# A change to a kernel

A Trainium2 kernel in raw Bass. Each change is traced through the code before it is run; then its result is given, and at the end why.

## The inputs

From the reference program:

~~~python
D_MODEL = 1024
BATCH = 1
SEQ = 256
DEPTH = 1
RET_WIDTH = D_MODEL
RET_HEADS = 8
RET_HEAD_DIM = RET_WIDTH // RET_HEADS
RET_CHUNK = 128
ROPE_BASE = 10000.0
LRU_WIDTH = D_MODEL
LRU_BLOCKS = 8
LRU_BLOCK_DIM = LRU_WIDTH // LRU_BLOCKS
LRU_C = 8.0
CONV_WIDTH = 4
MIX_WIDTH = RET_WIDTH + LRU_WIDTH
IN_SPLITS = (RET_WIDTH, 2 * RET_WIDTH, 3 * RET_WIDTH, 4 * RET_WIDTH, 4 * RET_WIDTH + LRU_WIDTH)
IN_WIDTH = 4 * RET_WIDTH + 2 * LRU_WIDTH
NORM_EPS = 1e-6
DEPTH_2 = 2
CTX_LEN = 256
GRID_W = 64
N_BRANCH = 3
BRANCH_W = D_MODEL // 2
HEAD_DIM = 64
ML_HEADS = 4
ML_HEAD_DIM = BRANCH_W // ML_HEADS
ML_CHUNK = 64
GQA_HEADS = BRANCH_W // HEAD_DIM
GQA_KV_HEADS = 2
GQA_GROUP = GQA_HEADS // GQA_KV_HEADS
NA_HEADS = BRANCH_W // HEAD_DIM
NA_WIN_R = 8
NA_WIN_C = 16
Q_BLOCK = 128
ROPE_THETA = 10000.0
FFN_DIM = ((8 * D_MODEL // 3 + 127) // 128) * 128
CONV_K = 3
EPS = 1e-6
IN_SPLITS_2 = tuple(sum(IN_SIZES[:i + 1]) for i in range(len(IN_SIZES) - 1))
def setup_inputs(seed=0):
    out = dict(first_inputs(seed))
    for name, value in second_inputs(seed + 1).items():
        if name != "x":
            out[name + "_2"] = value
    return out
def setup_inputs(seed=0):
    import zlib
    import numpy as np
    out = dict(_drawn_inputs(seed))
    spreads = {}
    factors = {'conv_b': 2.829,
     'gate_a_b': 34.225,
     'gate_x_b': 23.445,
     'g_post_ffn_2': 2.762,
     'g_ml_out_2': 3.097,
     'g_q_2': 8.0,
     'g_k_2': 8.0,
     'na_rpb_2': 25.557,
     'conv_b_2': 5.458}
    for name, (base, spread) in spreads.items():
        noise = np.random.default_rng([zlib.crc32(name.encode()), seed]).standard_normal(out[name].shape)
        drawn = base * np.exp(spread * noise) if base else spread * noise
        out[name] = jnp.asarray(drawn.astype(out[name].dtype))
    for name, factor in factors.items():
        out[name] = (out[name] * factor).astype(out[name].dtype)
    return out
~~~

## The kernel

This version passes the check below. Parts that the changes do not touch are left out, as marked.

~~~python
from contextlib import ExitStack
import numpy as np
import concourse.bass as bass
from concourse import mybir
F32 = mybir.dt.float32
F32R = mybir.dt.float32r
ACT = mybir.ActivationFunctionType
ALU = mybir.AluOpType
AX = mybir.AxisListType
P = 128
D = 1024
KD = D // P
T = 256
NT = T // P
TT = 2 * T
COLS = 512
KP = 2
RING = 4
# ... lines 19 to 23 left out
FIRST_MODS, APART = 16, 6
EARLY_MODS = FIRST_MODS + APART
BOTH_MODS = 2 * KD
EPS = 1e-6
HEADS = 8
MH = 4
AH = 8
# ... lines 31 to 33 left out
FB = FF // P
GRID = 64
WIN = 16
LAYERS = 2
# ... lines 38 to 72 left out
def stream():
# ... lines 74 to 77 left out
    for l in range(LAYERS):
        out += chunk("w_in_2", l, 0, 9)
        out += chunk("w_in_2", l, 9, 11) + chunk("w_branch", l, 0, 2, BW // P)
        for b in (1, 2):
            for half in range(2):
                out += chunk("w_in_2", l, 9 + 2 * b + half, 10 + 2 * b + half)
                out += chunk("w_branch", l, 2 * b + half, 2 * b + half + 1, BW // P)
        out += chunk("w_out_2", l, 0, 2)
        out += chunk("w_up", l, 0, FB // 2)
        out += chunk("w_down", l, 0, 2, FB)
    return out
def piece(name, l, c):
    return stream().index((name, l, c, 0))
# ... lines 91 to 97 stand in the diff
FIRST_UP = stream().index(("w_up", 0, 0, 0))
def mod_after():
    at = [5, 6, 7, 9, 12, 15, 18, 21, 24, 27, 30, 34, 37, 40, 42, 44]
# ... lines 101 to 120 left out
    before = (EARLY_MODS - slot + EARLY_SLOTS - 1) // EARLY_SLOTS
    return slot, before + n // MOD_SLOTS + 1, j - MOD_SLOTS if n >= MOD_SLOTS else slot + EARLY_SLOTS * (before - 1)
def build(nc, wst, mods_in, c_in, x_in, ctx_in, vec_in, tab_in, rot_in, decay_in, gatew_in, rowg_in, gout_in, bias_in, out, plan,
# ... lines 124 to 127 left out
    def sb(name, shape, at, dt=F32):
        return nc.alloc_sbuf_tensor_at(name, shape, dt, offset=base + int(at))
    resid = [sb("resid_c", [P, NT, D], 0), sb("resid_x", [P, NT, D], 8 * KB)]
# ... lines 131 to 133 left out
    w_hi = sb("w_hi", [P, RING, KP, COLS], 64 * KB, F32R)
    w_lo = sb("w_lo", [P, RING, KP, COLS], 80 * KB, F32R)
    R = 96 * KB
    C = R + 88.0625 * KB
    decay = sb("decay", [P, HEADS, T], 0)
    xT_hi = sb("xT_hi", [P, KD, T], 16 * KB, F32R)
    xT_lo = sb("xT_lo", [P, KD, T], 24 * KB, F32R)
# ... lines 141 to 149 left out
    sg = sb("sg", [P, NT, D], R + 56 * KB)
    glT = sb("glT", [P, HEADS, T], R + 73 * KB)
    rot = sb("rot", [P, 2, T], R + 81 * KB)
    rot_tmp = sb("rot_tmp", [P, 2, T], R + 83 * KB)
    sT = sb("sT", [P, 2, 3 * P], R + 85 * KB)
    xn1 = sb("xn1", [P, NT, D], R + 32 * KB)
# ... lines 156 to 158 left out
    S = R
# ... lines 160 to 193 left out
    at = [C]
# ... lines 195 to 202 left out
    modT = small("modT", [P, LAYERS, 48, 2])
# ... lines 204 to 209 left out
    gcol = small("gcol", [P, KD, 2])
    zero = small("zero", [P, 1])
    ss = small("ss", [P, 64])
    rs = small("rs", [P, 64])
    att = small("att", [P, 4, 4])
    eps = small("eps", [P, 1])
# ... lines 216 to 263 left out
    def shared(l, which):
        return l == 0 and which == "ffn"
    def halved(l, which):
        return l > 0 or which == "ffn"
    def ntmp_pair(l, which, gi, p):
        w = len(groups(l, which)[gi]) * P
        tmp = ntmp_low if l and which == "mix" else ptmp
        return tmp[:, p, 0:2 * w].rearrange("p (k t) -> p k t", k=2)
# ... lines 272 to 277 stand in the diff
        half = slice(h % 2 * HD, h % 2 * HD + HD)
        if kind == "ga":
            return (gqT_lo if lo else gqT_hi)[half, h // 2, cols]
        return nqT_lo[h // 2][half, cols] if lo else nqT_hi[half, h // 2, cols]
    def k_of(kind, lo, h, n):
        half = slice(h % 2 * HD, h % 2 * HD + HD)
# ... lines 284 to 335 left out
    bank = [es.enter_context(nc.psum_tensor(f"bank{b}", [P, 512], F32)) for b in range(8)]
# ... lines 337 to 339 left out
    hi_ready = es.enter_context(nc.semaphore("hi_ready"))
    lo_ready = es.enter_context(nc.semaphore("lo_ready"))
    piece_used = es.enter_context(nc.semaphore("piece_used"))
# ... lines 343 to 350 left out
    ctx_loaded = es.enter_context(nc.semaphore("ctx_loaded"))
# ... lines 352 to 357 left out
    gain_stored = es.enter_context(nc.semaphore("gain_stored"))
    gain_loaded = es.enter_context(nc.semaphore("gain_loaded"))
    class Counter:
        def __init__(self, name):
            self.name, self.sem, self.n = name, es.enter_context(nc.semaphore(name)), 0
        def next(self, key):
            self.n += 1
            plan[(self.name, key)] = (self.name, self.n)
            return self.sem, 1
        def at(self, key):
            assert planning or (self.name, key) in plan, (self.name, key)
            name, n = plan.get((self.name, key), (self.name, 1))
            return by_name[name], n
# ... lines 371 to 437 left out
    root_ready = Counter("root_ready")
    rows_ready = Counter("rows_ready")
# ... lines 440 to 445 stand in the diff
    right_ready = Counter("right_ready")
    yT_hi_ready = Counter("yT_hi_ready")
    yT_ready = Counter("yT_ready")
    gcol_ready = Counter("gcol_ready")
    stat_ready = Counter("stat_ready")
    zo_ready = Counter("zo_ready")
    eps_ready = Counter("eps_ready")
    signals = (acol_ready, blank_ready, gates_clear, gates_ready, ak_raw, ak_ready, aq_ready, bias_used, conv_done, conv_mid, conv_ready, exp_done,
               fT_hi_ready, fT_ready, ffn_prod, ffn_silu, floor_ready, gate_used, h1_ready, h1_squares, h1_sum, u1_ready, u1_squares, u1_sum, hT_hi_ready, hT_ready,
               hT_tmp_ready, k_ready, lam_ready, lam_scaled, log_ready, lru_a, lru_clamped, lru_e2, lru_gated, lru_hi,
# ... lines 456 to 462 stand in the diff
    turn = {"rot": 0, "acc": 0, "gemm": 0, "side": 0, "ret": 0, "score": 0, "turned": 0, "out": 0}
    pools = {"rot": [0, 1, 2, 3, 4, 5], "acc": [6, 7], "gemm": [0, 1, 2, 3], "side": [4, 5], "ret": [4, 5, 6, 7],
             "score": [4, 5], "turned": [6], "out": [7]}
    fills = [0] * 8
    pieces = [0]
    def take(pe, key, pool="rot"):
        b = pools[pool][turn[pool] % len(pools[pool])]
        turn[pool] += 1
        if uses[b]:
            pe.wait_ge(bank_drained[b], uses[b])
        uses[b] += 1
        plan[("bank", key)] = b, uses[b]
        return bank[b]
# ... lines 476 to 479 left out
    def filled(key):
        b = plan[("bank", key)][0]
        fills[b] += 1
        plan[("filled", key)] = ("bank", b, fills[b], pieces[0])
        return bank_filled[b], 1
    def psum(key):
        return bank[plan.get(("bank", key), (0, 1))[0]]
# ... lines 487 to 489 left out
    def drained_at(key):
        b, n = plan.get(("bank", key), (0, 1))
        return bank_drained[b], n
    def ffn_lag(l):
        last = l == LAYERS - 1
# ... lines 495 to 509 left out
        def next(self):
            return self.tell(self.chain, self.chain.n)
        def tell(self, counter, key):
            inc = counter.next(key)
            self.at = counter.name, counter.n
            return inc
# ... lines 516 to 519 left out
        def last(self):
            return by_name[self.at[0]], self.at[1]
        def mark(self, counter, key):
            plan[(counter.name, key)] = self.at
    A, W = Steps("act_chain"), Steps("dve_chain")
    with nc.Block() as block:
        @block.sync
        def _(sp):
            sp.dma_start(resid[1][:, 1, :], x_in[:, 1, :]).then_inc(x_loaded[1], 16)
            sp.dma_start(tab[:, 0:P], tab_in[:, 0:P]).then_inc(ident_loaded, 16)
            sp.dma_start(vec[:], vec_in).then_inc(vec_loaded, 16)
            def store_gain(l, which):
# ... lines 532 to 541 stand in the diff
                dst = gain_mix if which == "mix" else gain_ffn
                for c in range(2 if l == 0 else 1):
                    row = gain_rows[gain_index(l, which), c, :, :].rearrange("k p -> (k p)").unsqueeze(0)
# ... lines 545 to 553 stand in the diff
            for p in range(NPIECES):
                s = p % RING
                if p >= RING:
                    sp.wait_ge(lo_ready, p - RING + 1)
                sp.dma_start(w_raw[:, s, :], wst[p]).then_inc(raw_loaded[s], 16)
                if p in store_at:
                    store_gain(*store_at[p])
                if p in load_at:
                    load_gain(*load_at[p])
                if p == RING:
                    sp.dma_start(c_rows[:], c_in).then_inc(c_loaded, 16)
                if p == RING + 2:
                    sp.dma_start(rot[:], rot_in).then_inc(rot_loaded, 16)
                    sp.dma_start(tab[:, P:NTAB], tab_in[:, P:NTAB]).then_inc(tab_loaded, 16)
                if p == 2 * RING - 1:
                    sp.dma_start(gatew[:], gatew_in).then_inc(gatew_loaded, 16)
# ... lines 570 to 579 left out
        def _(pe):
            def gemm(banks, tiles, x_hi, x_lo, weights_stationary, beside=None, inputs=None,
# ... lines 582 to 589 left out
                for some, of in order:
                    for p in some:
# ... lines 592 to 598 left out
                        for key, subs in of:
# ... lines 600 to 614 left out
                            elif p == n - 1 and closes:
                                mm.then_inc(*filled(key))
                                b, count = plan[("filled", key)][1:3]
# ... lines 618 to 622 left out
            def blocks_T(key, n, x, xs):
                nt = xs.stop - xs.start
                per = 512 // nt
                return [((key, g), [(slice(j * nt, (j + 1) * nt), slice((g * per + j) * P, (g * per + j + 1) * P), xs)
                                    for j in range(per)]) for g in range(n // per)]
            def gemm_T(key, xs, x_hi, x_lo, n=4, tiles=KD, **more):
                gemm(blocks_T(key, n, None, xs), tiles, x_hi, x_lo, True, **more)
            def gemm_tok(key, tts, x_hi, x_lo, tiles=KD, cols=COLS, at=0, **more):
                per = 512 // cols
                banks = []
                for g in range(len(tts) // per):
                    banks.append(((key, g), [(slice(j * cols, (j + 1) * cols), slice(at, at + cols),
                                              slice(tts[g * per + j] * P, (tts[g * per + j] + 1) * P)) for j in range(per)]))
                gemm(banks, tiles, x_hi, x_lo, False, **more)
            pe.wait_ge(*blank_ready.at(0))
            for _ in range(WARM):
                pe.matmul(psum(("xT", 0))[:, 0:P], onrm[:, 0, 0:P], onrm[:, 0, 0:P], start=True, stop=True)
# ... lines 640 to 645 stand in the diff
                        mm = pe.transpose(ps[:, j * T + t * P:j * T + (t + 1) * P],
# ... lines 647 to 652 stand in the diff
                ps = take(pe, ("gate", n), "acc")
                pe.matmul(ps[:, 0:T], gatew[:, 0, n, :], xc[:, n, :], start=True, stop=True)
                mm = pe.matmul(ps[:, T:2 * T], gatew[:, 1, n, :], xc[:, n, :], start=True, stop=True)
                mm.then_inc(*filled(("gate", n)))
# ... lines 657 to 660 left out
            def ret_scores(h):
# ... lines 662 to 666 left out
                mm.then_inc(*filled(("rs", h)))
            def ret_out(h):
                pe.wait_ge(*drained_at(("rs", h)))
# ... lines 670 to 681 left out
            def norm_T(l, which, gi, pool="rot"):
# ... lines 683 to 686 left out
                for p in range(KD // 2):
                    if p % 2 == 0 and by_rows(l, which):
                        for t in of:
                            pe.wait_ge(*(right_ready if p else left_ready).at((l, which, t)))
# ... lines 691 to 700 left out
                    mm.then_inc(*filled(("nT", l, which, gi, p)))
                if gi and which == "ffn" and l != LAYERS - 1:
                    turn["rot"] -= KD // 2
            def gemm_by_groups(banks, l, which):
                at = pieces[0]
                n = KD // KP
# ... lines 707 to 713 stand in the diff
                        if gi == 0 and p == (n - 1 if shared(l, which) or late else n // 2):
                            norm_T(l, which, 1)
                        if gi == 0:
                            pieces[0] = at + p + 1
                            pe.wait_ge(hi_ready, at + p + 1)
                        pe.wait_ge(*hT_hi_ready.at((l, which, gi, p)))
                        turns = [(t, banks) for t in range(3)]
                        if shared(l, which) and p == 0:
                            turns = [(t, [bank_]) for bank_ in banks for t in range(3)]
                        for n_turn, (t, some) in enumerate(turns):
                            w, x = passes[t]
                            if n_turn < 3 and gi == 0 and w is w_lo:
                                pe.wait_ge(lo_ready, at + p + 1)
                            if n_turn < 3 and x is hT_lo:
                                pe.wait_ge(*hT_ready.at((l, which, gi, p)))
                            for key, pool_, subs, stationary in some:
# ... lines 730 to 751 left out
                                elif done:
                                    mm.then_inc(*filled(key))
                                    if gi == 0:
                                        b_, count = plan[("filled", key)][1:3]
# ... lines 756 to 792 left out
            def out_last():
                at = pieces[0]
                for t in range(NT):
                    for c in range(2):
                        key = (("out", c), t)
                        for p in range(2):
                            n = at + 2 * c + p
                            pieces[0] = max(pieces[0], n + 1)
                            if t == 0:
                                pe.wait_ge(hi_ready, n + 1)
                                pe.wait_ge(lo_ready, n + 1)
                                pe.wait_ge(*drained_at(("ry", 5 + KP * p)))
# ... lines 805 to 809 left out
                            if t == NT - 1:
                                mm.then_inc(piece_used, 1)
                        if t == NT - 1:
                            plan[("filled", key)] = ("piece", 0, at + 2 * (c + 1), at + 2 * (c + 1))
                        else:
                            mm.then_inc(*filled(key))
                            b, count = plan[("filled", key)][1:3]
# ... lines 817 to 823 stand in the diff
            gemm_T(("in", 3), xs, xT_hi, xT_lo, beside=first_gates)
            first_gates.finish()
            gemm_tok(("in", 4), [0, 1], xT_hi, xT_lo, beside=last_gates)
            last_gates.finish()
            gemm_tok(("in", 5), [0, 1], xT_hi, xT_lo, beside=early)
            for c in (6, 7, 8, 9):
                gemm_T(("in", c), xs, xT_hi, xT_lo, beside=early)
# ... lines 831 to 833 left out
            for c in range(2):
                gemm_tok(("out", c), [0, 1], mix_hi, mix_lo, beside=late, first_k=KD, closes=False,
                         inputs=None if c else lambda p: lru_y.at(KP * p + KP - 1))
            late.finish()
            for c in range(2):
                if c == 1:
                    norm_T(0, "mix", 0, "ret")
                gemm_tok(("out", c), [0, 1], mix_hi, mix_lo, tiles=4, opens=False, closes=False,
                         inputs=None if c else lambda p: drained_at(("ry", KP * p + KP - 1)))
            out_last()
            for l in range(LAYERS):
# ... lines 845 to 877 left out
                def attention(kind, v_, prob):
# ... lines 879 to 883 left out
                    def a_scores(h, t):
                        n, cols = keys(t), slice(t * P, (t + 1) * P)
# ... lines 886 to 931 left out
                gemm_by_groups(first, l, "mix")
# ... lines 933 to 1007 left out
                def merge(b, beside=None):
# ... lines 1009 to 1012 left out
                    for half in range(2):
                        if b:
                            gemm_T(("zg", l, b, half), qs, hT_hi, hT_lo, beside=beside)
                        if half == 0:
                            pe.wait_ge(*yT_ready.at((l, b)))
                        gemm_T(("br", l, b, half), qs, yT_hi, yT_lo, tiles=BW // P, beside=beside)
                def turn_mlstm():
                    pe.wait_ge(*ml_y.at(l))
                    for h in range(MH):
                        ps = take(pe, ("my", l, h), "ret")
                        for t in q_tts:
                            mm = pe.transpose(ps[:, t * P:(t + 1) * P], ptmp[:, t, h * P:(h + 1) * P], ident)
                        mm.then_inc(*filled(("my", l, h)))
                na = Beside(attention("na", nv, nprob), NA_EVERY[l], NA_SKIP[l])
# ... lines 1027 to 1032 stand in the diff
                             within=None if last or c == 0 else lambda: norm_T(0, "ffn", 0),
                             inputs=None if c else lambda p, l=l: merged_ready.at((l, KP * p + KP - 1)))
                if last:
                    norm_T(l, "ffn", 0)
                def turn_up():
                    for t in q_tts:
                        pe.wait_ge(*drained_at((("upt", l), t)))
                    for g in range(2):
# ... lines 1041 to 1045 left out
                        mm.then_inc(*filled((("up", l, 0), g)))
# ... lines 1047 to 1057 left out
                for c in range(2):
                    gemm_tok(("down", l, c), q_tts, fT_hi, fT_lo, tiles=FB, by_bank=c == 1,
                             inputs=None if c else lambda p, l=l: fT_ready.at((l, p)))
        hi_done = [0]
        @block.scalar
        def _(act):
            a = nc.scalar
            def split_hi(upto):
                while hi_done[0] < min(upto, NPIECES):
                    p = hi_done[0]
                    act.wait_ge(raw_loaded[p % RING], 16 * (p // RING + 1))
                    if p >= RING:
                        act.wait_ge(piece_used, p - RING + 1)
                    used = slice(0, USED_COLS[p])
                    a.activation(w_hi[:, p % RING, :, used], w_raw[:, p % RING, :].rearrange("p (k n) -> p k n", k=KP)[:, :, used],
                                 ACT.Copy).then_inc(hi_ready, 1)
                    hi_done[0] += 1
            def ahead(key):
                split_hi(plan.get(("filled", key), (0, 0, 0, 0))[3] + RING - 1)
            act.dma_start(resid[1][:, 0, :], x_in[:, 0, :]).then_inc(x_loaded[0], 16)
            act.wait_ge(*eps_ready.at(0))
            a.activation(rs[:, 60:61], eps[:], ACT.Sqrt).then_inc(*A.next())
            act.wait_ge(x_loaded[0], 16)
            a.activation(xn1[:, 0, :], resid[1][:, 0, :], ACT.Square, accum_out=ss[:, 0:1]).then_inc(*A.next())
# ... lines 1082 to 1087 stand in the diff
                act.wait_ge(*filled_at(("xT", g)))
                ps = psum(("xT", g))
                for j in range(2):
                    k = 2 * g + j
                    a.activation(xT_hi[:, k, :], ps[:, j * T:(j + 1) * T], ACT.Copy, scale=V("norm_in_g", k))\
                        .then_inc(*(A.tell(xT_hi_ready, g) if j else A.next()))
            a.activation(lam[:, 0, :], V("lambda", 0, HEADS), ACT.Abs).then_inc(*A.next())
            act.wait_ge(*A.last())
# ... lines 1096 to 1102 stand in the diff
                for g in range(2):
                    key = (("in", c), g)
                    ahead(key)
                    act.wait_ge(*filled_at(key))
                    for j in range(2):
                        n = 4 * c + 2 * g + j
                        a.activation(xc[:, n, :], psum(key)[:, j * T:(j + 1) * T], ACT.Identity, scale=V("conv_w", 24 + n),
                                     bias=V("conv_b", n)).then_inc(*(A.tell(taps_begun, n // 2) if j else A.next()))
            def lru_gate(n):
# ... lines 1112 to 1114 left out
                a.activation(lru_r[:, n, :], psum(key)[:, 0:T], ACT.Sigmoid, bias=V("gate_a_b", n)).then_inc(*A.next())
                a.activation(lru_i[:, n, :], psum(key)[:, T:2 * T], ACT.Sigmoid, bias=V("gate_x_b", n)).then_inc(*A.drain(key))
# ... lines 1117 to 1204 left out
            for n in range(4, HEADS):
# ... lines 1206 to 1209 left out
            ret_sqrt(5, False)
            split_hi(51)
# ... lines 1212 to 1233 stand in the diff
                a.activation(rows_of(l, which, t)[:, 0:COLS], rows_from(l, which, t)[:, 0:COLS], ACT.Copy, scale=ss[:, 4 + t:5 + t])\
                    .then_inc(*A.tell(left_ready, (l, which, t)))
            def norm_root(l, which, t, junk):
                act.wait_ge(*resid_ready.at((l, which, t)))
                a.activation(junk, resid[t // 2][:, t % 2, :], ACT.Square, accum_out=ss[:, 56 + t:57 + t]).then_inc(*A.next())
                act.wait_ge(*A.last())
                a.activation(rs[:, 56 + t:57 + t], ss[:, 56 + t:57 + t], ACT.Sqrt, scale=1.0 / D, bias=eps[:])\
                    .then_inc(*A.tell(root_ready, (l, which, t)))
            def norm_hi(l, which, gi, p):
                act.wait_ge(*hT_tmp_ready.at((l, which, gi, p)))
                if halved(l, which):
# ... lines 1245 to 1247 left out
                    a.activation(ntmp_pair(l, which, gi, p)[:, 0, :], psum(key)[:, 0:len(of) * P], ACT.Identity,
                                 scale=scol[:, 2 * p, s:s + 1], bias=modT[:, l, 8 * o + 2 * p, s:s + 1]).then_inc(*A.drain(key))
                    act.wait_ge(*A.last())
                a.activation(normed_pair(hT_hi, l, which, gi, p), ntmp_pair(l, which, gi, p), ACT.Copy)\
# ... lines 1252 to 1257 stand in the diff
            norm_hi(0, "mix", 0, 1)
            split_hi(LAST_OUT + 4)
            for p in (2, 3):
                norm_hi(0, "mix", 0, p)
            def out_squares(t, c):
                cols = slice(c * COLS, (c + 1) * COLS)
# ... lines 1264 to 1294 left out
            def output(l, which, w, tts, nxt):
                for c in range(2):
                    for g, t in enumerate(tts):
# ... lines 1298 to 1319 left out
                        if c:
                            act.wait_ge(*post_ms.at((l, which, t)))
                            act.wait_ge(*stat_ready.at((l, which, t)))
                            a.activation(rs[:, 4 + t:5 + t], ss[:, 9 + 2 * t:10 + 2 * t], ACT.Sqrt, scale=1.0 / D,
                                         bias=ss[:, 24 + t:25 + t]).then_inc(*A.tell(post_root, (l, which, t)))
# ... lines 1325 to 1356 left out
            for l in range(LAYERS):
# ... lines 1358 to 1593 left out
                for c in range(FB // 2 + lag):
                    if c < FB // 2:
                        for g in range(4 // per):
# ... lines 1597 to 1601 left out
                            for j in range(per):
                                q = g * per + j
                                blk = 2 * c + q % 2 + (FB if q >= 2 else 0)
                                a.activation(conv[:, q, conv_cols(c)], psum(key)[:, j * nq:(j + 1) * nq], ACT.Identity,
                                             scale=V(f"ffn_w{l}", 2 * FB + blk), bias=V(f"ffn_b{l}", blk))\
# ... lines 1607 to 1621 left out
        def _(dve):
            v = nc.vector
            lo_done = [0]
            def split_lo(upto):
                while lo_done[0] < min(upto, NPIECES):
                    p = lo_done[0]
                    dve.wait_ge(hi_ready, p + 1)
                    used = slice(0, USED_COLS[p])
                    v.tensor_tensor(w_lo[:, p % RING, :, used], w_raw[:, p % RING, :].rearrange("p (k n) -> p k n", k=KP)[:, :, used],
                                    w_hi[:, p % RING, :, used].bitcast(F32), ALU.subtract).then_inc(lo_ready, 1)
                    lo_done[0] += 1
            def ahead(key, more=0):
                split_lo(plan.get(("filled", key), (0, 0, 0, 0))[3] + RING - 1 + more)
# ... lines 1635 to 1637 left out
            v.memset(eps[:], EPS).then_inc(*W.tell(eps_ready, 0))
            dve.wait_ge(x_loaded[1], 16)
# ... lines 1640 to 1654 stand in the diff
                    k = 2 * g + j
                    v.scalar_tensor_tensor(xT_lo[:, k, :], ps[:, j * T:(j + 1) * T], V("norm_in_g", k),
# ... lines 1657 to 1662 stand in the diff
            dve.wait_ge(*W.last())
            v.tensor_tensor(lam[:, 2, :], lam[:, 2, :], lam[:, 3, :], ALU.add).then_inc(*W.next())
# ... lines 1665 to 1668 left out
            def modulations():
                for i, (m, sets) in enumerate(mod_jobs()):
                    l, j = divmod(m, MOD_BLOCKS)
                    split_lo(after[i] - 1)
                    slot, count, _ = mod_place(i)
                    dve.wait_ge(mod_loaded[slot], 16 * count)
                    if i:
                        dve.wait_ge(mod_used, i)
                    for s in sets:
                        w = mod_slot[slot]
                        product = w if s == sets[-1] else junk_of_mod(m)
                        mm = v.scalar_tensor_tensor(product, w, 1.0, c_rows[:, s, :], ALU.mult, ALU.mult,
                                                    accum_out=modT[:, l, j, s:s + 1])
# ... lines 1682 to 1684 left out
            def mod_ops(n):
                for _ in range(n):
                    next(mods, None)
            def mod_bias(l, j0, j1, sets, done):
                dve.wait_ge(mod_used, done)
                b = V(f"b_mod{l}", j0, j1 - j0).unsqueeze(2).to_broadcast([P, j1 - j0, sets])
                v.tensor_tensor(modT[:, l, j0:j1, 0:sets], modT[:, l, j0:j1, 0:sets], b, ALU.add).then_inc(*W.next())
# ... lines 1692 to 1762 left out
            def ret_lo(h):
                ahead(("ry", h))
                dve.wait_ge(*ret_hi.at(h))
                v.tensor_tensor(mix_lo[:, h, :], psum(("ry", h))[:, 0:T], mix_hi[:, h, :].bitcast(F32), ALU.subtract)\
                    .then_inc(*W.drain(("ry", h)))
# ... lines 1768 to 1770 left out
            def lru_input(n):
                ahead(("gate", n))
                dve.wait_ge(*drained_at(("gate", n)))
                v.tensor_tensor(lru_i[:, n, :], lru_i[:, n, :], xc[:, n, :], ALU.mult).then_inc(*W.tell(lru_ix, n))
            def lru_gating(n):
                ahead((("in", 6 + n // 4), n % 4 // 2))
                dve.wait_ge(*drained_at((("in", 6 + n // 4), n % 4 // 2)))
                v.tensor_tensor(xc[:, n, :], xc[:, n, :], glT[:, n, :], ALU.mult).then_inc(*W.tell(lru_gated, n))
            def lru_lo(n):
                dve.wait_ge(*lru_hi.at(n))
                v.tensor_tensor(mix_lo[:, HEADS + n, :], xc[:, n, :], mix_hi[:, HEADS + n, :].bitcast(F32), ALU.subtract)\
# ... lines 1782 to 1784 left out
            def lru_scan(n):
                dve.wait_ge(*W.last())
# ... lines 1787 to 1792 stand in the diff
            for i in range(2):
                conv_pair(i)
                split_lo(8 + i)
            mod_ops(2)
# ... lines 1797 to 1921 left out
            ret_lo(5)
            mod_ops(1)
            split_lo(56)
# ... lines 1925 to 1933 stand in the diff
                dve.wait_ge(*W.last())
                n = 2 if l == 0 or which == "mix" else 1
                v.tensor_scalar(scol[:, :, 0:n], modT[:, l, 8 * (o + 1):8 * (o + 2), 0:n], 1.0, None, ALU.add).then_inc(*W.next())
                dve.wait_ge(*W.last())
                v.tensor_tensor(scol[:, :, 0:n], scol[:, :, 0:n], pre.unsqueeze(2).to_broadcast([P, KD, n]), ALU.mult)\
                    .then_inc(*W.next())
            def post_gains(l, which):
# ... lines 1941 to 1948 stand in the diff
                v.reciprocal(ss[:, 4 + t:5 + t], rs[:, 56 + t:57 + t])\
                    .then_inc(*(W.tell(inv_ready, (l, which, t)) if by_rows(l, which) else W.next()))
                dve.wait_ge(*W.last())
                if not by_rows(l, which):
                    v.tensor_scalar(diag[:, t, :], ident, ss[:, 4 + t:5 + t], None, ALU.mult)\
                        .then_inc(*W.tell(diag_ready, (l, which, t)))
                    return
                v.tensor_scalar(rows_of(l, which, t)[:, COLS:D], rows_from(l, which, t)[:, COLS:D], ss[:, 4 + t:5 + t], None, ALU.mult)\
                    .then_inc(*W.tell(right_ready, (l, which, t)))
# ... lines 1958 to 1982 left out
            def norm_second(l, which):
                for p in range(KD // 2):
                    norm_tmp(l, which, 1, p)
# ... lines 1986 to 1995 stand in the diff
                split_lo(LAST_OUT + 1 + p)
                norm_lo(0, "mix", 0, p)
            split_lo(LAST_OUT + 3)
            norm_tmp(0, "mix", 0, 2)
            split_lo(LAST_OUT + 4)
# ... lines 2001 to 2003 left out
            def out_sum(t, c):
                key, cols = (("out", c), t), slice(c * COLS, (c + 1) * COLS)
# ... lines 2006 to 2045 left out
            for t in range(NT):
                split_lo(LAST_OUT + 9 + t)
                resid_rows(t)
            def post(l, which, w, tts, gains, nxt):
                split_lo(piece("w_out_2" if which == "mix" else "w_down", l, 1) + RING - 1)
                dve.wait_ge(gain_loaded, 16 * gain_loads(l, which))
                if nxt is not None:
# ... lines 2053 to 2059 stand in the diff
                    o = o_of(which, t)
                    v.tensor_scalar(ss[:, 24 + t:25 + t], ss[:, 8 + 2 * t:9 + 2 * t], 1.0 / D, EPS, ALU.mult, ALU.add)\
                        .then_inc(*W.tell(post_ms, (l, which, t)))
                    v.tensor_tensor(o[:, 0:COLS], o[:, 0:COLS], gains[:, t // 2, 0:COLS], ALU.mult).then_inc(*W.next())
                for g, t in enumerate(tts):
# ... lines 2065 to 2099 left out
                    if nxt is None:
                        for half in range(2):
                            cols = slice(half * COLS, (half + 1) * COLS)
# ... lines 2103 to 2564 left out
    cols = np.asarray(cols)
# ... lines 2566 to 2629 left out
    half = HD // 2
# ... lines 2631 to 2641 left out
    rot = np.stack([np.concatenate([np.cos(ang)] * 2), np.concatenate([-np.sin(ang), np.sin(ang)])], axis=1)
# ... lines 2643 to 2653 left out
    c0 = np.clip(p % GRID - WIN // 2, 0, GRID - WIN)[:, None, None]
# ... lines 2655 to 2660 left out
    tab, rot, decay = shape_tables()
# ... lines 2662 to 2688 left out
    plan = {}
# ... lines 2690 to 2694 left out
~~~

## The check

Each version is built for the chip and then run in the instruction-level simulator with its race detector on. The run must end, and the outputs must be finite and agree with the reference within bounds. A version can fail by a data race, a semaphore race, a deadlock, NaN or inf, wrong values, a read of memory that it has not written, or a refusal by the build. The simulator fills memory that was never written with NaN and refuses most reads of bytes that still belong to an earlier tile.

## Change 1, to the kernel above

~~~diff
--- before.py
+++ after.py
@@ -91,7 +91,7 @@
 NPIECES = len(stream())
 USED_COLS = [KV_COLS if name == "w_in_2" and c == 0 else COLS for name, _, c, _ in stream()]
 FIRST_MERGE = stream().index(("w_in_2", 0, 9, 0))
-WARM = 24
+WARM = 22
 LAST_OUT = stream().index(("w_out", 0, 0, KD // 2))
 FIRST_GA = stream().index(("w_in_2", 0, 3, 0))
 FIRST_DOWN = stream().index(("w_down", 0, 0, 0))
@@ -272,6 +272,8 @@
     gain_rows = nc.dram_tensor("gain_rows", (2 * LAYERS, 2, KD, P), F32, kind="Internal").ap()
     def gain_index(l, which):
         return 2 * l + (which == "ffn")
+    def gain_column(l, which):
+        return 1 if l and which == "ffn" else 0
     def gain_loads(l, which):
         return sum(2 if i < 2 else 1 for i in range(gain_index(l, which) + 1))
     def q_of(kind, lo, h, cols):
@@ -440,6 +442,8 @@
     xT_hi_ready = Counter("xT_hi_ready")
     xT_ready = Counter("xT_ready")
     xn_ready = Counter("xn_ready")
+    xn_inv = Counter("xn_inv")
+    xn_left = Counter("xn_left")
     diag_ready = Counter("diag_ready")
     inv_ready = Counter("inv_ready")
     left_ready = Counter("left_ready")
@@ -456,7 +460,7 @@
                lru_ix, lru_mult, lru_y, merged_hi, merged_ready, merged_sum, ml_e, ml_exp, ml_root, ml_ss, ml_w_ready,
                ml_y, mv_ready, c_ready, neg_max, post_ms, post_root, probT_used, qk_hi, square_ready, scaled, swapped, taps_begun, q_ready,
                qk_root, qk_ss, resid_ready, ret_hi, ret_root, ret_var, ret_y, root_ready, rows_ready, xT_hi_ready,
-               xT_ready, xn_ready, diag_ready, inv_ready, left_ready, right_ready, yT_hi_ready, yT_ready, gcol_ready, stat_ready, zo_ready, eps_ready)
+               xT_ready, xn_ready, xn_inv, xn_left, diag_ready, inv_ready, left_ready, right_ready, yT_hi_ready, yT_ready, gcol_ready, stat_ready, zo_ready, eps_ready)
     by_name = {c.name: c.sem for c in signals}
     by_name.update({f"bank_drained{b}": bank_drained[b] for b in range(8)})
     uses = [0] * 8
@@ -532,10 +536,10 @@
                 n = 2 if l == 0 else 1
                 sp.wait_ge(*gcol_ready.at((l, which)))
                 for c in range(n):
-                    sp.dma_start(gain_rows[gain_index(l, which), c, :, :].rearrange("k p -> p k"), gcol[:, :, c], allow_slow_non_contiguous=True)\
+                    sp.dma_start(gain_rows[gain_index(l, which), c, :, :].rearrange("k p -> p k"), gcol[:, :, gain_column(l, which) + c], allow_slow_non_contiguous=True)\
                         .then_inc(gain_stored, 16)
             def load_gain(l, which):
-                sp.wait_ge(gain_stored, 16 * gain_loads(l, which))
+                sp.wait_ge(gain_stored, 16 * gain_loads(l, "ffn" if l else which))
                 if l == 0 and which == "mix":
                     sp.wait_ge(mod_used, APART + 48)
                 sp.wait_ge(*(yT_ready.at((l, 1)) if which == "mix" else fT_ready.at((l, FB // 2 - 1))))
@@ -545,9 +549,9 @@
                     sp.dma_start(dst[:, 1 - c, :], row.to_broadcast([P, D])).then_inc(gain_loaded, 16)
             store_at, load_at = {}, {}
             for l in range(LAYERS):
-                store_at[piece("w_in_2", l, 9)] = l, "mix"
+                store_at[piece("w_in_2", l, 4 if l else 9)] = l, "mix"
                 load_at[piece("w_out_2", 0, 0) + 4 if l == 0 else piece("w_in_2", l, 13) + 4] = l, "mix"
-                store_at[piece("w_up", l, 4)] = l, "ffn"
+                store_at[piece("w_in_2", l, 5) if l else piece("w_up", l, 4)] = l, "ffn"
                 load_at[piece("w_down", l, 0) + 5] = l, "ffn"
             after, jobs = mod_after(), mod_jobs()
             m = 0
@@ -640,6 +644,8 @@
             pe.wait_ge(ident_loaded, 16)
             for g in range(KD // 2):
                 pe.wait_ge(*xn_ready.at(("b1", g // 2)))
+                if g == 0:
+                    pe.wait_ge(*xn_left.at(0))
                 ps = take(pe, ("xT", g))
                 for j in range(2):
                     for t in range(NT):
@@ -647,6 +653,32 @@
                                           xn1[:, t, (2 * g + j) * P:(2 * g + j + 1) * P], ident)
                 mm.then_inc(*filled(("xT", g)))
             xs = slice(0, T)
+            def gemm_first(banks):
+                at, n = pieces[0], KD // KP
+                for p in range(n):
+                    s = (at + p) % RING
+                    pieces[0] = at + p + 1
+                    pe.wait_ge(hi_ready, at + p + 1)
+                    pe.wait_ge(*xT_hi_ready.at(p))
+                    for t, (w, x) in enumerate(((w_hi, xT_hi), (w_hi, xT_lo), (w_lo, xT_hi))):
+                        if t == 1:
+                            pe.wait_ge(*xT_ready.at(p))
+                        if t == 2:
+                            pe.wait_ge(lo_ready, at + p + 1)
+                        for key, subs in banks:
+                            ps = psum(key) if p or t else take(pe, key)
+                            for i, (oc, wc, xcols) in enumerate(subs):
+                                for kk in range(KP):
+                                    k = p * KP + kk
+                                    mm = pe.matmul(ps[:, oc], w[:, s, kk, wc], x[:, k, xcols], start=(k == 0 and t == 0 and i == 0),
+                                                   stop=(k == KD - 1 and t == 2), skip_group_check=True)
+                            if t == 2 and key == banks[-1][0]:
+                                mm.then_inc(piece_used, 1)
+                                plan[("filled", key)] = ("piece", 0, at + n, at + n)
+                            elif t == 2 and p == n - 1:
+                                mm.then_inc(*filled(key))
+                                b, count = plan[("filled", key)][1:3]
+                                plan[("filled", key)] = ("bank", b, count, at + n)
             def gate(n):
                 pe.wait_ge(*conv_ready.at(n))
                 pe.wait_ge(gatew_loaded, 16)
@@ -707,7 +739,7 @@
                 late = l == 0 and which == "mix"
                 held, last_key = {}, banks[-1][0]
                 whole, rest_x, rest_w = (w_hi, hT_hi), (w_hi, hT_lo), (w_lo, hT_hi)
-                passes = (whole, rest_x, rest_w) if l and which == "ffn" else (whole, rest_w, rest_x)
+                passes = (whole, rest_w, rest_x) if l != (which == "ffn") else (whole, rest_x, rest_w)
                 for gi, of in enumerate(groups(l, which)):
                     a, b = of[0] * P, (of[-1] + 1) * P
                     for p in range(n):
@@ -817,7 +849,7 @@
                             plan[("filled", key)] = ("bank", b, count, at + 1)
             early = Beside(retention_early(), RET_EVERY, EARLY_SKIP)
             late = Beside(retention_late(), RET_EVERY // 2, 2 * RET_SKIP)
-            gemm_T(("in", 0), xs, xT_hi, xT_lo, inputs=xT_ready.at)
+            gemm_first(blocks_T(("in", 0), 4, None, xs))
             gemm_T(("in", 1), xs, xT_hi, xT_lo)
             gemm_T(("in", 2), xs, xT_hi, xT_lo)
             first_gates, last_gates = Beside(gates(0, 4), GATE_EVERY), Beside(gates(4, HEADS), GATE_EVERY)
@@ -1027,6 +1059,7 @@
                 merge(0, na)
                 merge(1, na)
                 na.finish()
+                turn["rot"] = 4
                 merge(2)
                 for c in range(2):
                     gemm_tok(("wo", l, c), q_tts, mg_hi, mg_lo, by_bank=c == 1,
@@ -1082,6 +1115,8 @@
             act.wait_ge(*A.last())
             act.wait_ge(*square_ready.at(0))
             a.activation(rs[:, 0:2], ss[:, 0:2], ACT.Sqrt, scale=1.0 / D, bias=eps[:]).then_inc(*A.tell(root_ready, "b1"))
+            act.wait_ge(*xn_inv.at(0))
+            a.activation(xn1[:, 1, 0:COLS], resid[1][:, 1, 0:COLS], ACT.Copy, scale=rs[:, 3:4]).then_inc(*A.tell(xn_left, 0))
             act.wait_ge(vec_loaded, 16)
             for g in range(KD // 2):
                 split_hi(g + 1)
@@ -1096,7 +1131,7 @@
             a.activation(lam[:, 1, :], lam[:, 0, :], ACT.Exp, scale=-1.0).then_inc(*A.next())
             act.wait_ge(*A.last())
             a.activation(lam[:, 2, :], lam[:, 1, :], ACT.Ln, bias=1.0).then_inc(*A.tell(lam_ready, 0))
-            split_hi(RING + 1)
+            split_hi(RING + 2)
             act.wait_ge(c_loaded, 16)
             a.activation(c_rows[:], c_rows[:], ACT.Silu).then_inc(*A.tell(c_ready, 0))
             def lru_in(c):
@@ -1212,22 +1247,21 @@
             tok(11, sg, ACT.Silu)
             split_hi(53)
             ret_sqrt(6, False)
+            act.wait_ge(*drained_at(("rs", HEADS - 1)))
+            act.dma_start(resid[0][:], ctx_in).then_inc(ctx_loaded, 16)
             ret_mix(4)
             split_hi(55)
             ret_mix(5)
             ret_sqrt(7, False)
-            act.wait_ge(*drained_at(("rs", HEADS - 1)))
-            act.dma_start(resid[0][:], ctx_in).then_inc(ctx_loaded, 16)
+            act.wait_ge(ctx_loaded, 16)
+            for t in range(NT):
+                a.activation(xn1[:, t, :], resid[0][:, t, :], ACT.Square, accum_out=ss[:, 56 + t:57 + t]).then_inc(*A.next())
+                act.wait_ge(*A.last())
+                a.activation(rs[:, 56 + t:57 + t], ss[:, 56 + t:57 + t], ACT.Sqrt, scale=1.0 / D, bias=eps[:])\
+                    .then_inc(*A.tell(root_ready, (0, "mix", t)))
             split_hi(56)
             ret_mix(6)
             ret_mix(7)
-            split_hi(LAST_OUT)
-            act.wait_ge(ctx_loaded, 16)
-            for t in range(NT):
-                a.activation(sg[:, t, :], resid[0][:, t, :], ACT.Square, accum_out=ss[:, 56 + t:57 + t]).then_inc(*A.next())
-                act.wait_ge(*A.last())
-                a.activation(rs[:, 56 + t:57 + t], ss[:, 56 + t:57 + t], ACT.Sqrt, scale=1.0 / D, bias=eps[:])\
-                    .then_inc(*A.tell(root_ready, (0, "mix", t)))
             def norm_left(l, which, t):
                 act.wait_ge(*A.last())
                 act.wait_ge(*inv_ready.at((l, which, t)))
@@ -1252,6 +1286,7 @@
                     .then_inc(*A.tell(hT_hi_ready, (l, which, gi, p)))
             for t in range(NT):
                 norm_left(0, "mix", t)
+            split_hi(LAST_OUT)
             split_hi(LAST_OUT + 2)
             norm_hi(0, "mix", 0, 0)
             split_hi(LAST_OUT + 3)
@@ -1640,15 +1675,13 @@
             v.scalar_tensor_tensor(xn1[:, 1, :], resid[1][:, 1, :], 1.0, resid[1][:, 1, :], ALU.mult, ALU.mult,
                                    accum_out=ss[:, 1:2]).then_inc(*W.tell(square_ready, 0))
             dve.wait_ge(*root_ready.at("b1"))
-            v.reciprocal(rs[:, 2:4], rs[:, 0:2]).then_inc(*W.next())
+            v.reciprocal(rs[:, 2:4], rs[:, 0:2]).then_inc(*W.tell(xn_inv, 0))
             dve.wait_ge(*W.last())
-            for half in range(2):
+            for half, t in ((0, 0), (1, 0), (1, 1)):
                 cols = slice(half * COLS, (half + 1) * COLS)
-                for t in range(NT):
-                    v.tensor_scalar(xn1[:, t, cols], resid[1][:, t, cols], rs[:, 2 + t:3 + t], None, ALU.mult)\
-                        .then_inc(*(W.tell(xn_ready, ("b1", half)) if t == NT - 1 else W.next()))
+                v.tensor_scalar(xn1[:, t, cols], resid[1][:, t, cols], rs[:, 2 + t:3 + t], None, ALU.mult)\
+                    .then_inc(*(W.tell(xn_ready, ("b1", half)) if t == half else W.next()))
             for g in range(KD // 2):
-                split_lo(g + 1)
                 dve.wait_ge(*xT_hi_ready.at(g))
                 ps = psum(("xT", g))
                 for j in range(2):
@@ -1657,6 +1690,7 @@
                                            xT_hi[:, k, :].bitcast(F32), ALU.mult, ALU.subtract)\
                         .then_inc(*(W.drain(("xT", g)) if j else W.next()))
                 W.mark(xT_ready, g)
+                split_lo(g + 1)
             split_lo(RING)
             dve.wait_ge(*lam_ready.at(0))
             v.tensor_scalar(lam[:, 3, :], V("lambda", 0, HEADS), -1.0, 0.0, ALU.mult, ALU.max).then_inc(*W.next())
@@ -1787,6 +1821,7 @@
                 dve.wait_ge(*lru_a.at(n))
                 v.tensor_tensor_scan(xc[:, n, :], lru_r[:, n, :], lru_i[:, n, :], 0.0, ALU.mult, ALU.add).then_inc(*W.next())
             split_lo(RING + 1)
+            split_lo(RING + 2)
             dve.wait_ge(*c_ready.at(0))
             mod_ops(2)
             split_lo(6)
@@ -1925,9 +1960,6 @@
             mod_ops(2)
             ret_lo(6)
             mod_ops(1)
-            ret_lo(7)
-            mod_ops(1)
-            mod_bias(0, 0, 16, 2, EARLY_MODS)
             def norm_gains(l, which):
                 o = 0 if which == "mix" else 3
                 pre = V(f"g_pre_{which}{l}", 0, KD)
@@ -1941,8 +1973,8 @@
                 o = 0 if which == "mix" else 3
                 dve.wait_ge(*W.last())
                 g_post = V(f"g_post_{which}{l}", 0, KD)
-                n = 2 if l == 0 else 1
-                v.tensor_tensor(gcol[:, :, 0:n], modT[:, l, 8 * (o + 2):8 * (o + 3), 0:n],
+                n, c0 = 2 if l == 0 else 1, gain_column(l, which)
+                v.tensor_tensor(gcol[:, :, c0:c0 + n], modT[:, l, 8 * (o + 2):8 * (o + 3), 0:n],
                                 g_post.unsqueeze(2).to_broadcast([P, KD, n]), ALU.mult).then_inc(*W.tell(gcol_ready, (l, which)))
             def norm_right(l, which, t):
                 dve.wait_ge(*root_ready.at((l, which, t)))
@@ -1986,10 +2018,13 @@
                     if p:
                         norm_lo(l, which, 1, p - 1)
                 norm_lo(l, which, 1, KD // 2 - 1)
+            for t in range(NT):
+                norm_right(0, "mix", t)
+            ret_lo(7)
+            mod_ops(1)
+            mod_bias(0, 0, 16, 2, EARLY_MODS)
             v.memset(acol[:], 0.0).then_inc(*W.tell(gates_clear, 0))
             norm_gains(0, "mix")
-            for t in range(NT):
-                norm_right(0, "mix", t)
             split_lo(LAST_OUT)
             for p in range(2):
                 norm_tmp(0, "mix", 0, p)
@@ -2053,7 +2088,10 @@
                     if which == "ffn":
                         v.memset(acol[:], 0.0).then_inc(*W.tell(gates_clear, l + 1))
                     norm_gains(*nxt)
-                    post_gains(*nxt)
+                    if nxt != (1, "ffn"):
+                        post_gains(*nxt)
+                    if nxt == (1, "mix"):
+                        post_gains(1, "ffn")
                 for g, t in enumerate(tts):
                     ahead(((w, l, 0), g), g > 0 and which == "mix")
                     dve.wait_ge(*drained_at(((w, l, 0), g)))
~~~

### Trace

1. The hunks, in order.
   - WARM goes from 24 to 22.
   - `gain_column` is new.
   - Counters `xn_inv` and `xn_left` are new and enter `signals`.
   - `store_gain` reads a chosen gcol column, `load_gain` waits on a larger gain_stored, and both layer 1 stores move to w_in_2 chunks 4 and 5.
   - PE waits on `xn_left` and gains `gemm_first`.
   - `passes` flips for one case, and `turn["rot"] = 4` precedes merge(2).
   - ACT writes part of xn1, and one `split_hi` grows to RING + 2.
   - The ctx DMA, squares and roots move up, with junk in xn1 instead of sg. `split_hi(LAST_OUT)` moves down.
   - DVE computes three xn1 parts, and `split_lo(g + 1)` follows xT_lo. `split_lo(RING + 2)` is new.
   - `norm_right` precedes `ret_lo(7)`.
   - `post_gains(1, "ffn")` joins the (1, "mix") point.

2. Is the ACT read of `resid[1][:, 1, 0:COLS]` ordered after its load? ACT itself waits only on x_loaded[0]. DVE waits on x_loaded[1], squares that row and signals `square_ready`, and ACT waits on `square_ready` before the root. The row is therefore present. `scale=rs[:, 3:4]` comes from the reciprocal that signals `xn_inv`. DVE's junk square in xn1[:, 1] also precedes it.

3. Are all xn1 parts covered before the transposes?
   - DVE does (half 0, t 0), count 1; then (1, 0) on the chain; then (1, 1), count 2.
   - PE g=0 waits for count 1 and xn_left, which covers both token rows of columns 0..511. g=1 follows in PE order.
   - g=2 and g=3 wait for count 2, which a later DVE instruction in the same FIFO signals after (1, 0).

   Four writes cover four quarters, and nothing is missing.

4. `gemm_first`: T=256 gives per=2, so there are two keys.
   - The transposes took rot banks 0..3, so the keys take 4 and 5.
   - At p=0, t=0, i=0, kk=0 start is set, which clears the bank's bits. kk=1 accumulates. i=1 has start False on disjoint columns whose bits are clear, so it overwrites. The PSUM page of the Trainium skill states exactly this idiom as valid.
   - The middle trip p=2 uses slot 2, k=4,5, and waits for hi 3, xT_hi 3rd, xT_ready 2 and lo 3.
   - At the last trip, p=3, key 0 increments its bank_filled. The last key increments piece_used on every p, four in all, and records ("piece", 0, 4, 4), the form `out_last` also uses.

   The products are hi·hi, hi·lo and lo·hi. The sum is complete.

5. Can those waits form a cycle? For each g, ACT does split_hi(g+1) and then xT_hi. DVE does xT_lo g and then split_lo(g+1). PE needs xT_ready p, then lo p+1, in the order in which DVE makes them. ACT split_hi(6) handles p=5, needing raw 5 (lo 2) and piece_used 2. Both come without anything later on ACT. DVE's split_lo(6) then needs hi 6, which ACT gives before `c_ready`. No cycle appears.

6. `passes`: (0, mix) has 0 != False, which is False, so rest_x now comes before rest_w. (0, ffn) and (1, mix) keep rest_w second, and (1, ffn) keeps rest_x second. Only (0, mix) changes. Its waits test `w is w_lo` and `x is hT_lo`, so they follow the order. Every piece needs both operands anyway. The code that uses `held` is left out.

7. `turn["rot"] = 4`: can a live bank be reused? `take` waits for `bank_drained[b]` to reach all earlier uses, so the data is safe. The later takes form the same rotation at another offset. At layer 0 merge(2) takes two banks per call, eight in all, so zg and br of a half stay distinct. The first banks, 4 and 5, may wait for the scores, and `na.finish()` has already issued that attention.

8. Gains.
   - `post_gains(1, "mix")` writes column 0 and `post_gains(1, "ffn")` column 1 of gcol [P, KD, 2].
   - Could a store of (0, ffn) still be reading them? `post` first waits for gain_loaded at 16·4 = 64. Those loads waited for gain_stored 64, so the stores are finished.
   - In total there are 2+2+1+1 = 6 stores, and layer 1 loads wait for 96, all of them, so the two DMAs sharing the semaphore cannot confuse the wait. The DMA page of the Trainium skill warns about just such partial counts.
   - SP blocks at layer 1 chunk 4 for gcol_ready. DVE reaches that point needing pieces up to w_down chunk 1 + 3, which were issued earlier, and gain_loaded, issued at w_down+5. It does not hang.

9. Is modT[:, 1, 40:48] already summed and biased at `post(0, "ffn")`? The calls of `mod_bias` for layer 1 are left out. No printed line shows that range unfinished there.

10. ctx load: resid_c and decay both cover bytes 0..8K. The DMA keeps its wait for `drained_at(("rs", HEADS - 1))`. Could ACT block there before ret_mix(4) while rs 7 needs ret_mix(4)? The PE order is in `retention_late`, left out. ACT has already passed ret_sqrt(6), and nothing printed makes rs 7 depend on ret_mix(4).

11. Junk in xn1, R+32K..40K: the squares follow ret_sqrt(7), which presumably consumes head 7's output statistics, so retention operands should be spent. The neighbours' layout is left out. norm_right waits for root_ready, after both the square's writes and the root.

12. Does the new order around norm_left hang?
    - ACT: split_hi(56), ret_mix(6), ret_mix(7), norm_left (waits inv_ready), split_hi(LAST_OUT).
    - DVE: ret_lo(6), norm_right, ret_lo(7).
    - `ret_lo(6)` calls `ahead(("ry", 6))`, which may ask for lo up to pieces+3, as much as 59, needing hi 59 before inv_ready exists.
    - ACT would meet that if ret_mix calls its own `ahead` on the same key, whose formula is identical (filled piece + RING - 1). The printed ACT consumer `lru_in` does so. ret_mix's body is left out, so this stays the main risk.
    - ret_lo(7)'s ahead comes after norm_right, so inv_ready does not depend on it. root_ready precedes ret_mix(6) on ACT, so norm_right cannot block on the mixes.

13. The moved mod_bias(0, 0, 16) still precedes norm_gains(0, "mix"). norm_right uses only roots and resid, not modT.

14. Weighing: every printed chain closes. What stays open is the ahead/norm_left order, the xn1 region and the layer 1 modulation timing, each in unprinted lines. The riskiest new access is the ACT write of xn1[:, 1, 0:COLS], closed by `act.wait_ge(*xn_inv.at(0))` and PE's wait for xn_left. The forecast is a pass, with a hang as the likeliest alternative.

Verdict before the run: it passes the check (chance of passing: 77 in 100).

### Result

The version failed with a data race.

~~~text
RaceCondition: Single-core race (core 0)
READ(scol_120) without proper synchronization with prior op WRITE(scol_120) which is DVE instruction #298, but this READ is only synchronized with DVE instructions through #297.
Prior Instruction I-15536 : DVE TensorTensor wait:S[dve_chain]>=116 out=[dt.float32@scol_120_set:[[16, 128], [1, 16]]] in=[dt.float32@scol_120_set:[[16, 128], [1, 16]], dt.float32@vec_112_set+120:[[596, 128], [1, 8], [0, 2]]] op=AluOpType.mult  update:S[dve_chain]++1
Current Instruction I-15542 : DVE TensorScalarPtr wait:S[bank_filled4]>=8 out=[dt.float32@ptmp_89_set:[[2048, 128], [1, 256]]] in=[dt.float32@bank4_set:[[512, 128], [1, 256]], dt.float32@scol_120_set+1:[[16, 128], [1, 1]], dt.float32@modT_115_set+1:[[192, 128], [1, 1]]] op0=AluOpType.mult reverse0=False op1=AluOpType.add reverse1=False apply_transpose=False is_tensor_scalar_addr=False is_scalar_tensor_tensor=False is_tensor_tensor_scan=False negate_second_output=False  update:S[dve_chain]++1
Prior Instruction Traceback:
  File 
~~~

## Trying a fix

The message says that a DVE TensorScalarPtr, holding only bank_filled4 >= 8, reads scol_120 while DVE instruction #298, the TensorTensor multiply, is its last writer, and DVE is synchronized only through #297. The writer is the last line of `norm_gains(0, "mix")`; the reader is likely the first `norm_tmp(0, "mix", 0, p)`. Before the change, `norm_right` stood between them, and its `dve.wait_ge(*W.last())` after the reciprocal also covered the scol write. The change moved `norm_right` above `norm_gains`, leaving only `split_lo(LAST_OUT)`, which waits for no DVE step. A repair has to wait for the final multiply. Ending `norm_gains` with that wait also serves `norm_gains(*nxt)` for (1, "ffn"), where skipping `post_gains` removed its opening wait. The traceback is cut after "File".

~~~diff
--- before.py
+++ after.py
@@ -1970,4 +1970,5 @@
                 v.tensor_tensor(scol[:, :, 0:n], scol[:, :, 0:n], pre.unsqueeze(2).to_broadcast([P, KD, n]), ALU.mult)\
                     .then_inc(*W.next())
+                dve.wait_ge(*W.last())
             def post_gains(l, which):
                 o = 0 if which == "mix" else 3
~~~

The wait names the increment attached to the last scol write, so every later DVE read of scol is ordered after it. It waits only for an instruction already issued on DVE, so it adds no cycle and changes no count. The moves of `norm_right` and of the gains stay. The remaining risk is a fault that this one hid: the early read of modT[:, 1, 40:48], the waits around the layer 1 stores, or the rotated banks. A pass is more likely. Chance of passing: 82 in 100.

The patched version passed the check.

The run confirms that the added wait orders the `scol` write before its reader; the patched version was not run on a chip. It cures the fault and keeps the whole change. For (0, "ffn") and (1, "mix") `post_gains` already opened with that wait. That (1, "ffn") needed it is unproven. Naming `norm_tmp` as the reader was a guess at left-out lines.

## Why change 1 failed

The rule comes from the message: the checker wants a wait or an explicit drain that covers a DVE write before a later DVE read of the same bytes, and queue order alone does not satisfy it. Before the change these lines were protected by the wait inside `norm_right`, whose reciprocal is issued after the write.

Chip (not run): the Trainium skill's VectorE page measured stale per-partition scalars between consecutive DVE ops without a semaphore, and says one intervening op removes it. Whether `split_lo` issues an op here is not settled by the printed lines, so harm is possible but unproven.

The trace in hindsight. Step 13 went wrong. It checked the move in one direction only: "norm_right uses only roots and resid, not modT." That is true, but it never asked what the removed neighbour had been ordering for the code after it. The answer was printed: `norm_gains` ended in `.then_inc(*W.next())` with no wait after it, and `norm_tmp(0, "mix", 0, p)` follows in the new order. That it reads `scol` could be inferred from `norm_hi`, which uses `scale=scol[:, 2 * p, s:s + 1]` in its own half of the work.

Step 14's "every printed chain closes" was therefore false.

Step 7's "two banks per call" assumed a 256-column `qs` at layer 0, which no printed line gives. Its safety argument rests on `take` waiting for the drain and does not need that count.

Step 12's main risk, the `ahead` against `norm_left` order, stands unchanged in the patched version, which passed, so it was no deadlock there.

To carry over. When a block is moved or removed on one engine, list the waits inside it and check which writes before its old place they covered for reads after it. The checker asks for such a wait or an explicit drain before any VectorE read of bytes that an earlier VectorE op wrote, whether the read is a per-partition scalar or a tensor. On the chip the DRAIN does not make such a read safe between two consecutive ops.
